# A change to a kernel

A Trainium2 kernel in raw Bass. Each change is traced through the code before it is run; then its result is given, and at the end why.

## The inputs

From the reference program:

~~~python
D_MODEL = 1024
BATCH = 1
SEQ = 512
DEPTH = 2
N_MIXERS = 2
HEAD_DIM = 64
ROPE_THETA = 10000.0
NORM_EPS = 1e-6
NSA_HEADS = 16
NSA_KV_HEADS = 4
CMP_LEN = 32
CMP_STRIDE = 16
CMP_HIDDEN = 256
SLC_LEN = 64
SLC_TOPK = 16
WIN_LEN = 512
FORCE_BONUS = 1e4
SLC_Q_CHUNK = 16
NSA_IN_DIM = NSA_HEADS * HEAD_DIM + 6 * NSA_KV_HEADS * HEAD_DIM + 3 * NSA_HEADS
SWA_HEADS = 16
SWA_KV_HEADS = 2
SWA_WINDOW = 128
SWA_IN_DIM = SWA_HEADS * HEAD_DIM + 2 * SWA_KV_HEADS * HEAD_DIM
Q_BLOCK = 128
D_FF = 2816
CONV_WIDTH = 3
N_A = (DEPTH + 1) // 2
N_B = DEPTH // 2
N_MIXERS_2 = 4
ROPE_THETA_2 = 500000.0
LN_EPS = 1e-5
RMS_EPS = 1e-6
MAX_POS_OFFSET = 4096
DIFF_HEADS = 8
DIFF_HEAD_DIM = 64
FOX_HEADS = 16
FOX_HEAD_DIM = 64
MLA_HEADS = 16
MLA_NOPE = 64
MLA_ROPE = 32
MLA_V = 64
MLA_Q_RANK = 384
MLA_KV_RANK = 256
MOBA_HEADS = 16
MOBA_HEAD_DIM = 64
MOBA_BLOCK = 256
MOBA_TOPK = 3
MOBA_Q_CHUNK = 32
PARTIAL_ROT = 64 // 4
DEEPNORM_ALPHA = (2 * DEPTH) ** 0.25
def setup_inputs(seed=0):
    out = dict(first_inputs(seed))
    for name, value in second_inputs(seed + 1).items():
        if name != "x":
            out[name + "_2"] = value
    return out
def setup_inputs(seed=0):
    import zlib
    import numpy as np
    out = dict(_drawn_inputs(seed))
    spreads = {}
    factors = {'nsa_cmp_pe': 5.905,
     'nsa_gate_b': 3.392,
     'swa_sinks': 2.851,
     'ffn_conv_b': 3.724,
     'norm_mix': 5.32,
     'norm_final': 2.709,
     'diff_lambda_q1_2': 200.0,
     'diff_lambda_q2_2': 8.0,
     'diff_lambda_k2_2': 8.0,
     'diff_subln_g_2': 117.378,
     'ffn_conv_b_2': 8.0,
     'swa_b_o': 8.0,
     'diff_lambda_k1_2': 8.0}
    for name, (base, spread) in spreads.items():
        noise = np.random.default_rng([zlib.crc32(name.encode()), seed]).standard_normal(out[name].shape)
        drawn = base * np.exp(spread * noise) if base else spread * noise
        out[name] = __import__('jax').numpy.asarray(drawn.astype(out[name].dtype))
    for name, factor in factors.items():
        out[name] = (out[name] * factor).astype(out[name].dtype)
    return out
~~~

## The kernel

This version passes the check below. Parts that the changes do not touch are left out, as marked.

~~~python
from contextlib import ExitStack
import numpy as np
import concourse.bass as bass
from concourse import mybir
F32 = mybir.dt.float32
F32R = mybir.dt.float32r
I32 = mybir.dt.int32
ALU = mybir.AluOpType
ACT = mybir.ActivationFunctionType
AX = mybir.AxisListType
P = 128
S = 512
D = 1024
KT = D // P
QT = S // P
# ... lines 16 to 41 left out
                  ("gate_b", 1), ("subln", 1), ("b_f", 1), ("lam", 4 * HD), ("pe", 2 * 2 * 16),
                  ("w2", 2 * 2 * HD), ("inv_freq", 1), ("sign", 1), ("valid", 1)]:
    PARAM[_name] = PARAM_N
    PARAM_N += _n
MIX, FFN, FINAL, LN1G, LN1B, LN2G, LN2B = 0, 2, 4, 5, 7, 9, 11
# ... lines 47 to 52 stand in the diff
CAUSAL = dict(
    k0=[0, 0, 0, 0], w=[128, 256, 384, 512], off=[0, 128, 384, 768],
    groups=[(4, 0, 512), (5, 512, 512), (6, 1024, 256)],
    blocks=[(0, 0, 0, 512), (1, 1, 512, 384), (3, 1, 896, 128), (2, 2, 1024, 256)],
)
# ... lines 58 to 87 left out
        before = next(z for z in range(8) if sum(CMP_AFTER[:z + 1]) > y)
# ... lines 89 to 139 left out
def four_layers(nc, x_in, stream, params, consts, positions, out, forget_rows):
    layers = plan()
    with ExitStack() as ctx:
        def sb(name, shape, dt=F32):
            return ctx.enter_context(nc.sbuf_tensor(name, shape, dt))
        def sem(name):
            return ctx.enter_context(nc.semaphore(name))
        X = sb("X", [P, KT * S])
# ... lines 148 to 154 left out
        WK = sb("WK", [P, 6, S])
# ... lines 156 to 160 left out
        ONE_F = sb("ONE_F", [P, P])
        ONE_R = sb("ONE_R", [P, P], F32R)
        PR = sb("PR", [P, PARAM_N])
        ST = sb("ST", [P, 5, QT])
        SC = sb("SC", [P, 38])
        GT = sb("GT", [P, 48 * QT])
        NM = sb("NM", [P, 2, 4])
        SM = sb("SM", [P, 2, 4])
# ... lines 169 to 188 left out
        MV = shaped("MV", o + 32768, [2, QT, 2, P], F32R)
# ... lines 190 to 213 left out
        GV = shaped("GV", o + 32768, [2, QT, 4, P], F32R)
# ... lines 215 to 230 left out
        PS = ctx.enter_context(nc.psum_tensor("PS", [P, 8, S], F32))
# ... lines 232 to 245 left out
        x_updated = sem("x_updated")
        consts_ready = sem("consts_ready")
        angles_ready = sem("angles_ready")
        tables_ready = sem("tables_ready")
# ... lines 250 to 263 stand in the diff
        h_lo = [sem("h_lo_even"), sem("h_lo_odd")]
        gate_act = sem("gate_act")
        gate_pe = sem("gate_pe")
        gate_done = sem("gate_done")
        q_out = {k: sem(f"q_out_{k}") for k in LAYERS[:3]}
# ... lines 269 to 339 left out
        def tile(buf, t, off=0, n=S, p0=0, p1=P):
            if isinstance(t, int):
                return buf[p0:p1, t * S + off:t * S + off + n]
            return buf[p0:p1, bass.ds(t * S + off, n)]
# ... lines 344 to 356 left out
            def link(self, ins):
                self.sig(ins)
                self.wait()
# ... lines 360 to 364 left out
        def normalised(k, t):
            return WK[:, t % 4] if NORMS[k][0] == "rms" else tile(X, t)
        block = ctx.enter_context(nc.Block())
        @block.sync
        def _(sp):
            for j in range(KT // 2):
                sp.dma_start(X[:, 2 * j * S:2 * (j + 1) * S], x_in[:, 2 * j * S:2 * (j + 1) * S]
# ... lines 372 to 410 left out
            for t in range(KT):
                sp.wait_ge(normed, 3 * KT + t + 1)
                sp.dma_start(out[:, t * S:(t + 1) * S], tile(X, t)).then_inc(out_landed, 16)
            sp.wait_ge(out_landed, 16 * KT)
        @block.gpsimd
        def _(pool):
            pool.wait_ge(ones_ready, 1)
            def split_one(c, i=0):
# ... lines 419 to 421 left out
                ones = SC[:, SC_ONE:SC_ONE + 1].to_broadcast([P, 32])
# ... lines 423 to 425 left out
                pool.tensor_tensor(WL[:, w], raw[:, w], hi.bitcast(F32), ALU.subtract
                                   ).then_inc(chunk_split, 1)
            def split_spare(n, kind):
                first, hi, low = spare[kind]
                pool.wait_ge(spare_landed, 16 * (n + 1))
                ones = SC[:, SC_ONE:SC_ONE + 1].to_broadcast([P, 32])
# ... lines 432 to 434 left out
                pool.tensor_tensor(low[:], first[:], hi[:].bitcast(F32), ALU.subtract).then_inc(spare_split, 1)
            def split(c, end):
                loops = (end - c) // SLOTS
                if loops > 1:
                    with pool.Fori(0, loops) as i:
                        for y in range(SLOTS):
                            split_one(c + y, i)
# ... lines 442 to 448 stand in the diff
                                       ).then_inc(h_lo[1], 1)
            def merged(n, q):
                kind = q["kind"]
                c = q["proj_chunk"] + (7 if kind == "fox" else 6)
                last = q["out_chunk"] + SPARE_TILE
                def scale(m, b):
                    pool.wait_ge(m_factor, before("m_factor", kind) + m + 1)
                    for t in range(QT):
# ... lines 457 to 468 left out
                def k_rest(u, c):
# ... lines 470 to 475 left out
                    pool.tensor_tensor(MKL[0:HD, y, 0], RQ[0:HD, 1], MKH[0:HD, y, 0].bitcast(F32), ALU.subtract)
                    pool.tensor_tensor(MKL[HD:P, y, 1], RQ[HD:P, 1], MKH[HD:P, y, 1].bitcast(F32), ALU.subtract
                                       ).then_inc(k_lo, 1)
                    pool.wait_ge(k_lo, before("k_lo", kind) + u + 1)
                def squares_rest(u):
                    pool.wait_ge(post_hi, u + 1)
                    pool.tensor_tensor(SQL[:], SQ[:], SQH[:].bitcast(F32), ALU.subtract).then_inc(post_lo, 1)
                def out_rest(t):
                    pool.wait_ge(out_hi, before("out_hi", kind) + t + 1)
                    pool.tensor_tensor(tile(HL, t), O[:, t], tile(HH, t).bitcast(F32), ALU.subtract
                                       ).then_inc(out_lo, 1)
                if kind == "fox":
                    split(q["proj_chunk"] + 3, c)
                    for u in range(8):
# ... lines 490 to 493 left out
                        scale(2 * u, 0)
# ... lines 495 to 498 left out
                        scale(2 * u + 1, 1)
# ... lines 500 to 505 left out
                else:
# ... lines 507 to 512 left out
                    for u in range(7):
# ... lines 514 to 516 left out
                        scale(u, 0)
# ... lines 518 to 528 left out
                    scale(7, 0)
# ... lines 530 to 541 left out
            def grouped(n, q):
# ... lines 543 to 545 left out
                def scale(m):
                    pool.wait_ge(m_factor, before("m_factor", kind) + m + 1)
                    for t in range(QT):
# ... lines 549 to 557 left out
                def out_rest(t):
                    pool.wait_ge(out_hi, before("out_hi", kind) + t + 1)
                    pool.tensor_tensor(tile(HL, t), O[:, t], tile(HH, t).bitcast(F32), ALU.subtract
# ... lines 561 to 564 left out
                def add_sines(u):
# ... lines 566 to 569 left out
                    pool.tensor_tensor(WK[:, 1], WK[:, 3], WK[:, 2], ALU.add).then_inc(q_roped[kind], 1)
                def rest_q(u, m):
# ... lines 572 to 577 left out
                    pool.tensor_tensor(MQ[0:HD, y, 0], WK[0:HD, 1], WK[0:HD, 5], ALU.subtract)
                    pool.tensor_tensor(MQ[HD:P, y, 1], WK[HD:P, 1], WK[HD:P, 5], ALU.subtract).then_inc(q_lo, 1)
# ... lines 580 to 586 left out
                for m in range(8 * per):
# ... lines 588 to 599 left out
                    if nsa or i == 0:
                        scale(m)
# ... lines 602 to 614 left out
            for n, q in enumerate(layers):
                split(done, q["proj_chunk"] + 3)
                norm_lo(2 * n)
                done = q["gu_chunk"] + 3
                if q["kind"] in MERGED:
                    merged(n, q)
# ... lines 621 to 626 stand in the diff
                high, low = (WH[:, w], WL[:, w]) if isinstance(w, int) else spare[w][1:]
                for k in range(n_k):
                    h = high[:, (k0 + k) * P:(k0 + k + 1) * P]
                    l = low[:, (k0 + k) * P:(k0 + k + 1) * P]
                    pe.matmul(to, h, his[k], start=start and k == 0, stop=False)
# ... lines 632 to 643 left out
            def sums(to, squares):
                for b in range(QT):
                    last = pe.matmul(to(b), squares[:, b * P:(b + 1) * P], ONE_F[:, 0:1], start=True, stop=True)
                return last
            h_his = [tile(HH, k) for k in range(KT)]
            h_los = [tile(HL, k) for k in range(KT)]
            def h_wait(k_norm):
                return lambda k: pe.wait_ge(h_lo[k % 2], KT // 2 * k_norm + k // 2 + 1)
            def keep_busy(bank, n):
                for _ in range(n):
# ... lines 654 to 684 stand in the diff
                kind, c0, nsa = q["kind"], q["proj_chunk"], q["kind"] == "nsa"
                maps, steps, shape, per = MAPS[kind], SCORE_STEPS[kind], SHAPE[kind], PER_PAIR[kind]
                ns, ng = len(steps), len(shape["groups"])
                def proj(part, y=0, k0=0, k1=CT):
                    c = c0 + chunk_at(kind, part, y)
# ... lines 690 to 695 left out
                def turn_v(i):
# ... lines 697 to 699 left out
                    for b in range(QT):
# ... lines 701 to 747 left out
                def scores_cmp(u):
                    if u == 0:
                        pe.wait_ge(cmp_stored, 1)
                    for t in range(QT):
# ... lines 752 to 758 left out
                def turn_cmp(u):
                    pe.wait_ge(c_scaled, u + 1)
                    for t in range(QT):
# ... lines 762 to 836 left out
                if nsa:
# ... lines 838 to 856 left out
                    for b in range(QT):
# ... lines 858 to 908 left out
            def merged(n, q, k_norm):
# ... lines 910 to 914 left out
                def turn_v(u):
                    x = 3 * u + (3 if fox else 2)
                    pe.wait_ge(mv_out, before("mv_out", kind) + u + 1)
                    for b in range(QT):
# ... lines 919 to 1081 left out
                keep_busy(2, 8)
# ... lines 1083 to 1097 left out
            def out_project(n, q):
                c = q["out_chunk"] - 1
                for t in range(SPARE_TILE + 1, OUT_TILES):
                    if t >= 6:
                        pe.wait_ge(x_updated, 2 * KT * n + t - 3)
# ... lines 1103 to 1169 left out
                norm(kn + 1)
                feed_forward(n, q)
            norm(8)
        @block.scalar
        def _(act):
# ... lines 1175 to 1181 stand in the diff
                    else:
# ... lines 1183 to 1196 stand in the diff
                    if kind == "ln":
                        act.wait_ge(normed, KT * (k - 5) + t + 1)
                    act.activation(tile(HH, t), normalised(k, t), ACT.Copy).then_inc(h_hi, 1)
                for t in range(KT):
                    act.wait_ge(scaled_x, KT * k + t + 1)
                    if kind == "ln":
                        act.activation(tile(X, t), WK[:, t % 4], ACT.Identity, scale=param("norms", gain * KT + t),
                                       bias=param("norms", bias * KT + t)).then_inc(normed, 1)
# ... lines 1205 to 1208 left out
                if kind == "ln":
                    hi(KT - 1)
            def grouped(n, q):
# ... lines 1212 to 1217 left out
                def evac_k(r, part, y):
# ... lines 1219 to 1223 left out
                    else:
                        act.activation(WK[:, r % 2], bank, ACT.Identity, bias=param("b_qkv", 8)).then_inc(k_out[kind], 1)
                def evac_q(u):
# ... lines 1227 to 1231 left out
                    if nsa:
                        act.activation(WK[:, 0], bank, ACT.Copy, scale=0.125).then_inc(q_out[kind], 1)
                    else:
                        act.activation(WK[:, 0], bank, ACT.Identity, bias=SC[:, SC_BIAS + u:SC_BIAS + u + 1], scale=0.125
# ... lines 1236 to 1248 left out
                def evac_v(i, part, y):
# ... lines 1250 to 1254 left out
                    else:
                        act.activation(WK[:, 4], bank, ACT.Identity, bias=param("b_qkv", 9)).then_inc(mv_out, 1)
                def first_v(i):
                    act.wait_ge(mv_turned, before("mv_turned", kind) + i + 1)
                    b, v = divmod(i, 2)
                    act.activation(GV[:, b, :, 2 * v:2 * v + 2, 0:HD],
                                   PS[:, 4 + i % 2].rearrange("p (t h d) -> p t h d", t=QT, h=2), ACT.Copy
# ... lines 1262 to 1275 left out
                def exps(m, s):
                    act.wait_ge(m_max, before("m_max", kind) + ns * m + s + 1)
                    b = m % 2
                    for t, a in steps[s]:
                        w, o = shape["w"][t], shape["off"][t]
                        last = act.activation(GP[:, b, o:o + w], PS[:, (ns * m + s) % 3, a:a + w], ACT.Exp,
                                              bias=NM[:, b, t:t + 1], accum_out=SM[:, b, t:t + 1])
                    last.then_inc(m_probs, 1)
                def sink(m):
                    act.activation(ES[:, m % 2], NM[:, m % 2], ACT.Exp, bias=param("sinks", m)).then_inc(sink_ready, 1)
                def exp_cmp(u):
                    act.wait_ge(c_shift, u + 1)
                    act.activation(CS[:], CS[:], ACT.Exp).then_inc(c_probs, 1)
# ... lines 1289 to 1301 left out
                def scale_odd(m):
                    act.wait_ge(m_factor, before("m_factor", kind) + m + 1)
                    for t in range(QT):
                        a, w = shape["off"][t], shape["w"][t]
                        last = act.activation(GP[:, 1, a:a + w], GP[:, 1, a:a + w], ACT.Copy, scale=RR[:, 1, t:t + 1])
# ... lines 1307 to 1319 left out
                if nsa:
# ... lines 1321 to 1332 left out
                    act.activation(WK[0:48, 5], bank[0:48], ACT.Sigmoid, bias=param("gate_b", 0, 1, 0, 48)
# ... lines 1334 to 1352 left out
                    act.preload_act_table(ACT.Exp)
                else:
                    act.preload_act_table(ACT.Exp)
# ... lines 1356 to 1401 left out
            def merged(n, q):
# ... lines 1403 to 1411 left out
                def plain_q(u):
                    bank, y = tile_of(3 * u + 1), u % 2
                    act.activation(MQ[0:HD, y, 0], bank[0:HD], ACT.Copy, scale=0.125)
                    act.activation(MQ[HD:P, y, 1], bank[HD:P], ACT.Copy, scale=0.125)
                    act.activation(MQ1[0:HD, y, 0], bank[0:HD], ACT.Copy, scale=0.125)
                    act.activation(MQ1[HD:P, y, 1], bank[HD:P], ACT.Copy, scale=0.125).then_inc(q_hi, 1)
# ... lines 1418 to 1428 left out
                def evac_q(u):
# ... lines 1430 to 1432 left out
                    act.activation(WK[:, 0], bank, ACT.Copy, scale=0.125).then_inc(q_out[kind], 1)
# ... lines 1434 to 1448 left out
                def v_first(u):
# ... lines 1450 to 1452 left out
                    if fox:
                        to, src = MV[:, y, :, :, 0:HD], bank.rearrange("p (t h d) -> p t h d", t=QT, h=2)
                    else:
                        to, src = MV[:, y, :, 0], bank.rearrange("p (t d) -> p t d", t=QT)
                    act.activation(to, src, ACT.Copy).then_inc(mv_hi, 1)
                def exps(m, b):
                    for step, bank in enumerate(TILES_OF_BANK):
                        act.wait_ge(m_max, before("m_max", kind) + 3 * m + step + 1)
                        for t in TILES_OF_BANK[bank]:
                            a, w, o = SCORE_AT[t][1], CAUSAL["w"][t], CAUSAL["off"][t]
                            last = act.activation(MP[:, b, o:o + w], PS[:, bank, a:a + w], ACT.Exp, bias=NM[:, b, t:t + 1],
# ... lines 1464 to 1483 left out
                if fox:
                    act.preload_act_table(ACT.Exp)
                    bank = tile_of(0)
                    act.activation(WK[0:16, 0], bank[0:16], ACT.Identity, bias=param("b_f", 0, 1, 0, 16)
# ... lines 1488 to 1490 left out
                    own.link(act.activation(WK[0:16, 2], WK[0:16, 1], ACT.Exp, scale=-1.0))
                    act.activation(WK[0:16, 3], WK[0:16, 2], ACT.Ln, bias=1.0).then_inc(forget_act, 1)
                    plain_k(0)
                    act.preload_act_table(ACT.Exp)
# ... lines 1495 to 1534 left out
                act.preload_act_table(ACT.Exp)
                act.wait_ge(lam_dve, 1)
                act.activation(SC[:, SC_LAM + 2:SC_LAM + 4], SC[:, SC_LAM:SC_LAM + 2], ACT.Exp).then_inc(lam_act, 1)
# ... lines 1538 to 1542 left out
                def square(u):
                    if u:
                        act.wait_ge(post_sum, u)
                    act.activation(SQ[:], O[:, u], ACT.Square).then_inc(post_sq, 1)
                    act.wait_ge(post_sq, u + 1)
                    act.activation(SQH[:], SQ[:], ACT.Copy).then_inc(post_hi, 1)
                def root(u):
                    if u not in (6, 7):
                        act.preload_act_table(ACT.Sqrt)
# ... lines 1552 to 1558 left out
                    act.activation(RD[:, u % 2], sums, ACT.Sqrt, bias=SC[:, SC_EPS:SC_EPS + 1], scale=1.0 / P
# ... lines 1560 to 1567 left out
                for u in range(8):
# ... lines 1569 to 1584 left out
                    if more:
                        if u >= 2:
                            root(u - 2)
                            act.preload_act_table(ACT.Exp)
# ... lines 1589 to 1611 left out
            def feed_forward(n, q):
                c = q["gu_chunk"]
                act.preload_act_table(ACT.Silu)
                with act.Fori(0, FT // 2) as i:
                    for y in range(2):
# ... lines 1617 to 1619 left out
                        act.activation(WK[:, y], PS[:, 2 * y], ACT.Identity, scale=param("conv", cw + 2),
                                       bias=param("conv", cw + 3)).then_inc(conv_first, 1)
                        act.wait_ge(conv_done, i * 2 + (n * FT + y + 1))
                        act.activation(WK[:, 2 + y], WK[:, y], ACT.Silu).then_inc(silu_done, 1)
            def angles():
                act.wait_ge(angles_ready, 1)
                act.activation(RS[:], WK[:, 2], ACT.Sin)
                act.activation(RC[:], WK[:, 3], ACT.Sin, scale=-1.0, bias=SC[:, SC_HALF_PI:SC_HALF_PI + 1]
# ... lines 1628 to 1647 left out
        def _(dve):
# ... lines 1649 to 1651 left out
            def split(src, hi, lo):
                own.link(dve.tensor_copy(hi, src))
                return dve.tensor_tensor(lo, src, hi.bitcast(F32), ALU.subtract)
            def diagonals(to, factors):
                return dve.tensor_tensor(to.rearrange("p (b c) -> p b c", b=QT), IDF[:].unsqueeze(1).to_broadcast([P, QT, P]),
                                         factors.unsqueeze(2).to_broadcast([P, QT, P]), ALU.mult)
            def accumulate(k, t):
                if t == 0 or t == KT - 1:
                    return
                if NORMS[k][0] == "ln":
                    dve.wait_ge(x_updated, KT * (k - 1) + t + 1)
                    if t > 1:
                        dve.wait_ge(x_added, (KT - 2) * (k - 5) + t - 1)
                    dve.tensor_tensor(WK[:, 5], WK[:, 5] if t > 1 else tile(X, 0), tile(X, t), ALU.add
                                      ).then_inc(x_added, 1)
                dve.wait_ge(squared, KT * k + t + 1)
                if t > 1:
                    dve.wait_ge(added, (KT - 2) * k + t - 1)
                dve.tensor_tensor(WK[:, 4], WK[:, 4] if t > 1 else WK[:, 0], WK[:, t % 2], ALU.add
                                  ).then_inc(added, 1)
            def norm(k):
                kind, gain, bias = NORMS[k]
                def centre(t):
# ... lines 1675 to 1696 stand in the diff
                for t in range(KT):
# ... lines 1698 to 1706 stand in the diff
                    else:
                        if t >= 4:
                            dve.wait_ge(h_lo[t % 2], KT // 2 * k + (t - 4) // 2 + 1)
                        dve.scalar_tensor_tensor(out=normalised(k, t), in0=tile(X, t),
                                                 scalar=param("norms", gain * KT + t), in1=PS[:, 3],
# ... lines 1712 to 1714 left out
                if kind == "ln" and k < 8:
                    lo(KT - 2)
            def grouped(n, q):
# ... lines 1718 to 1730 left out
                def rope(src, to, out_of, done, k):
# ... lines 1732 to 1736 left out
                    dve.tensor_tensor(to, WK[:, 3], WK[:, 2], ALU.add).then_inc(done, 1)
# ... lines 1738 to 1745 left out
                def rest_k(x):
                    dve.wait_ge(k_hi, before("k_hi", kind) + x + 1)
                    dve.tensor_tensor(GKL[HD:P, 2 * x], O[0:HD, 4 + x], GKH[0:HD, 2 * x].bitcast(F32), ALU.subtract)
                    dve.tensor_tensor(GKL[0:HD, 2 * x + 1], O[HD:P, 4 + x], GKH[HD:P, 2 * x + 1].bitcast(F32), ALU.subtract
                                      ).then_inc(k_lo, 1)
                def first_rope():
                    if nsa:
                        rope(WK[:, 0], WK[:, 1], q_out[kind], q_roped[kind], 1)
                    else:
# ... lines 1755 to 1758 left out
                        dve.tensor_tensor(WK[:, 1], WK[:, 3], WK[:, 2], ALU.add).then_inc(q_roped[kind], 1)
                        dve.wait_ge(q_roped[kind], 1)
                def first_rest():
                    dve.wait_ge(q_first, before("q_first", kind) + 1)
                    dve.tensor_tensor(MQ[0:HD, 0, 0], WK[0:HD, 1], WK[0:HD, 5], ALU.subtract)
                    dve.tensor_tensor(MQ[HD:P, 0, 1], WK[HD:P, 1], WK[HD:P, 5], ALU.subtract).then_inc(q_lo, 1)
                def rest_v(i):
                    dve.wait_ge(mv_hi, before("mv_hi", kind) + i + 1)
                    b, v = divmod(i, 2)
                    dve.tensor_tensor(GV[:, b, :, 2 * v:2 * v + 2, HD:P],
                                      PS[:, 4 + i % 2].rearrange("p (t h d) -> p t h d", t=QT, h=2),
                                      GV[:, b, :, 2 * v:2 * v + 2, 0:HD].bitcast(F32), ALU.subtract).then_inc(mv_lo, 1)
                def blocks(kv):
# ... lines 1772 to 1776 left out
                    for g in range(GROUPS):
                        a, z = HD * (g % 2), HD * (g % 2) + HD
                        src = O[a:z, 2 * kv + g // 2].rearrange("p (n l q) -> p l n q", l=8, q=2)
                        for par in range(2):
                            dst = BLK[HD * par:HD * par + HD, :].rearrange("p (l c) -> p l c", l=16)
                            for lh in range(2):
                                pe_col = (kv * 2 + par) * 16 + 8 * lh
                                pe_part = param("pe", pe_col, 8, a, z).unsqueeze(2).to_broadcast([HD, 8, NCMP - 1])
                                last = dve.tensor_tensor(dst[:, 8 * lh:8 * lh + 8, g * NCMP:g * NCMP + NCMP - 1],
                                                         src[:, :, lh:lh + NCMP - 1, par], pe_part, ALU.add)
# ... lines 1787 to 1791 left out
                def gates():
                    dve.wait_ge(gate_pe, 1)
                    own.link(dve.tensor_copy(GT[:].rearrange("p (c t) -> p c t", t=QT),
                                             PS[:, 3, 0:QT * 48].rearrange("p (t c) -> p c t", t=QT)))
                    g0 = GT[:].rearrange("p (h b t) -> p h b t", b=3, t=QT)[:, :, 0, 0]
# ... lines 1797 to 1802 left out
                def cmp_rest():
# ... lines 1804 to 1807 left out
                    dve.tensor_tensor(low[HD:P, :, 0], keys[:, :, 0], high[0:HD, :, 0], ALU.subtract)
                    dve.tensor_tensor(low[0:HD, :, 1], keys[:, :, 1], high[0:HD, :, 1], ALU.subtract)
                    for g in range(GROUPS):
                        a, h = g * NCMP, g % 2 * NCMP
                        for z in (h, HD + h):
                            last = dve.tensor_tensor(VC[z:z + NCMP, g, HD:P], PS[a:a + NCMP, 5, 0:HD],
                                                     VC[a:a + NCMP, g, 0:HD].bitcast(F32), ALU.subtract)
                    last.then_inc(cmp_stored, 1)
                def maxima(m):
                    b = m % 2
                    for s, places in enumerate(steps):
# ... lines 1819 to 1821 left out
                        for t, a in places:
                            last = dve.tensor_reduce(NM[:, b, t:t + 1], PS[:, (ns * m + s) % 3, a:a + shape["w"][t]], AX.X,
# ... lines 1824 to 1829 left out
                        dve.tensor_scalar(two, two, SC[:, SC_SINK + m:SC_SINK + m + 1], None, ALU.min
                                          ).then_inc(m_max, 1)
                def factor(m):
# ... lines 1833 to 1835 left out
                    if nsa:
                        k = QT * (3 * (2 * u + h) + 1 + x)
                        own.link(dve.reciprocal(RR[:, b], SM[:, b]))
                        dve.tensor_tensor(RR[:, b], RR[:, b], GT[:, k:k + QT], ALU.mult).then_inc(m_factor, 1)
                    else:
                        dve.wait_ge(sink_ready, m + 1)
                        own.link(dve.tensor_tensor(SM[:, b], SM[:, b], ES[:, b], ALU.add))
                        dve.reciprocal(RR[:, b], SM[:, b]).then_inc(m_factor, 1)
                def shift_cmp(u):
# ... lines 1845 to 1847 left out
                    mask = MSK[:, 2].bitcast(F32).rearrange("p (t n) -> p t n", t=QT).unsqueeze(2)
                    own.link(dve.tensor_tensor(CS[:].rearrange("p (t h n) -> p t h n", t=QT, h=2),
                                               PS[:, bank_at(kind, "q", u), 0:2 * P].rearrange("p (t h n) -> p t h n", t=QT, h=2),
                                               mask.to_broadcast([P, QT, 2, NCMP]), ALU.add))
                    own.link(dve.tensor_reduce(CM[:], cmp3, AX.X, ALU.max))
                    dve.tensor_tensor(cmp3, cmp3, CM[:].unsqueeze(2).to_broadcast([P, 8, NCMP]), ALU.subtract
                                      ).then_inc(c_shift, 1)
                def factor_cmp(u):
                    dve.wait_ge(c_probs, u + 1)
                    own.link(dve.tensor_reduce(CM[:], cmp3, AX.X, ALU.add))
                    own.link(dve.reciprocal(CF[:], CM[:]))
                    by_head = CF[:].rearrange("p (t h) -> p h t", h=2)
                    gate = GT[:].rearrange("p (h b t) -> p h b t", b=3, t=QT)[:, 2 * u:2 * u + 2, 0]
                    dve.tensor_tensor(by_head, by_head, gate, ALU.mult).then_inc(c_factor, 1)
                def turned_cmp_rest(u):
                    dve.wait_ge(c_hi, u + 1)
                    dve.tensor_tensor(PTC[HD:P], PS[0:HD, bank_at(kind, "q", u)], PTC[0:HD].bitcast(F32), ALU.subtract
                                      ).then_inc(c_lo, 1)
                def turned_rest(m, gs):
                    for g in gs:
                        bank, place, width = shape["groups"][g]
                        dve.wait_ge(m_hi, before("m_hi", kind) + ng * m + g + 1)
                        dve.tensor_tensor(GTL[:, place:place + width], PS[:, TURN_BANK[g], 0:width],
                                          GTH[:, place:place + width].bitcast(F32), ALU.subtract).then_inc(m_lo, 1)
                def total(head):
                    a, z = HD * (head % 2), HD * (head % 2) + HD
                    dve.wait_ge(m_part, before("m_part", kind) + head + 1)
                    dve.tensor_tensor(O[a:z, head // 2], PS[a:z, AV_BANK], WK[a:z, 4], ALU.add).then_inc(m_out, 1)
# ... lines 1876 to 1899 left out
                else:
                    own.link(dve.tensor_scalar(SC[:, SC_SINK:SC_SINK + HEADS], param("sinks", 0, HEADS), -1.0, None, ALU.mult))
# ... lines 1902 to 1939 left out
            def merged(n, q):
# ... lines 1941 to 1951 left out
                def plain_q(u):
                    bank, y = PS[:, proj_bank(3 * u + 1)], u % 2
                    dve.wait_ge(q_hi, before("q_hi", kind) + u + 1)
                    dve.scalar_tensor_tensor(out=MQ[HD:P, y, 0], in0=bank[0:HD], scalar=0.125,
                                             in1=MQ[0:HD, y, 0].bitcast(F32), op0=ALU.mult, op1=ALU.subtract)
                    dve.scalar_tensor_tensor(out=MQ[0:HD, y, 1], in0=bank[HD:P], scalar=0.125,
                                             in1=MQ[HD:P, y, 1].bitcast(F32), op0=ALU.mult, op1=ALU.subtract
                                             ).then_inc(q_lo, 1)
                def forget():
# ... lines 1961 to 1970 left out
                    own.link(dve.tensor_tensor(z, WK[0:16, 3], z, ALU.subtract))
                    own.link(dve.tensor_tensor_scan(WK[0:16, 2], WK[0:16, 1], z, 0.0, ALU.mult, ALU.add))
                    plain_k(0)
                    split(WK[0:16, 2], FRH[:], FRL[:]).then_inc(forget_dve, 1)
                def plain_k(u):
                    bank, y = PS[:, proj_bank(3 * u + 2)], u % 2
                    dve.wait_ge(k_hi, before("k_hi", kind) + u + 1)
                    dve.tensor_tensor(MKL[0:HD, y, 0], bank[0:HD], MKH[0:HD, y, 0].bitcast(F32), ALU.subtract)
                    dve.tensor_tensor(MKL[HD:P, y, 1], bank[HD:P], MKH[HD:P, y, 1].bitcast(F32), ALU.subtract
                                      ).then_inc(k_lo, 1)
                def rope(u, y, out_of, cosines, start, done):
# ... lines 1982 to 1985 left out
                    dve.tensor_tensor(RQ[:, y], RQ[:, y], WK[:, 2], ALU.add).then_inc(done, 1)
# ... lines 1987 to 1991 left out
                def rest_q(u):
                    y = u % 2
                    dve.wait_ge(q_hi, before("q_hi", kind) + u + 1)
                    dve.tensor_tensor(MQ[HD:P, y, 0], RQ[0:HD, 0], MQ[0:HD, y, 0].bitcast(F32), ALU.subtract)
                    dve.tensor_tensor(MQ[0:HD, y, 1], RQ[HD:P, 0], MQ[HD:P, y, 1].bitcast(F32), ALU.subtract
                                      ).then_inc(q_lo, 1)
                def v_rest(u):
# ... lines 1999 to 2001 left out
                    if fox:
                        to, hi = MV[:, y, :, :, HD:P], MV[:, y, :, :, 0:HD]
                        src = bank.rearrange("p (t h d) -> p t h d", t=QT, h=2)
                    else:
                        to, hi, src = MV[:, y, :, 1], MV[:, y, :, 0], bank.rearrange("p (t d) -> p t d", t=QT)
                    dve.tensor_tensor(to, src, hi.bitcast(F32), ALU.subtract).then_inc(mv_lo, 1)
                def maxima(m, b):
                    for step, bank in enumerate(TILES_OF_BANK):
                        dve.wait_ge(m_scores, before("m_scores", kind) + 3 * m + step + 1)
                        for t in TILES_OF_BANK[bank]:
                            a, w = SCORE_AT[t][1], CAUSAL["w"][t]
                            last = dve.tensor_reduce(NM[:, b, t:t + 1], PS[:, bank, a:a + w], AX.X, ALU.max, negate=True)
                        last.then_inc(m_max, 1)
                def factor(m, b, done):
                    dve.wait_ge(m_probs, before("m_probs", kind) + 3 * m + 3)
                    dve.reciprocal(RR[:, b], SM[:, b]).then_inc(m_factor, done)
                def mix(u):
                    dve.wait_ge(m_probs, before("m_probs", kind) + 6 * u + 6)
                    own.link(dve.reciprocal(RR[:, 1], SM[:, 1]))
                    own.link(dve.tensor_scalar(RR[:, 1], RR[:, 1], SC[:, SC_LAM + 4:SC_LAM + 5], None, ALU.mult))
# ... lines 2022 to 2024 left out
                    for t in range(QT):
                        a, w = CAUSAL["off"][t], CAUSAL["w"][t]
                        last = dve.scalar_tensor_tensor(out=PC[:, a:a + w], in0=MP[:, 1, a:a + w], scalar=RR[:, 1, t:t + 1],
                                                        in1=MP[:, 0, a:a + w], op0=ALU.mult, op1=ALU.add)
                    last.then_inc(m_mixed, 1)
                def turned_rest(m, gs):
                    for g in gs:
                        place, width = CAUSAL["groups"][g][1], TURN_WIDTH[g]
                        dve.wait_ge(m_hi, before("m_hi", kind) + 3 * m + g + 1)
                        dve.tensor_tensor(MTL[:, place:place + width], PS[:, TURN_BANK[g], 0:width],
                                          MTH[:, place:place + width].bitcast(F32), ALU.subtract).then_inc(m_lo, 1)
                def total(m):
                    a, z = HD * (m % 2), HD * (m % 2) + HD
                    dve.wait_ge(m_part, before("m_part", kind) + m + 1)
                    dve.tensor_tensor(O[a:z, m // 2], PS[a:z, AV_BANK], WK[a:z, 2], ALU.add).then_inc(m_out, 1)
# ... lines 2040 to 2071 left out
                def normalise(u):
                    dve.wait_ge(post_root, u + 1)
                    dve.reciprocal(RD[:, u % 2], RD[:, u % 2]).then_inc(post_inverse, 1)
                    dve.wait_ge(post_inverse, u + 1)
                    dve.scalar_tensor_tensor(out=O[:, u], in0=O[:, u], scalar=SC[:, SC_GAIN:SC_GAIN + 1],
# ... lines 2077 to 2102 left out
            def lambdas():
# ... lines 2104 to 2106 left out
                dve.tensor_reduce(SC[:, SC_LAM:SC_LAM + 2], prod, AX.X, ALU.add).then_inc(lam_dve, 1)
                dve.wait_ge(lam_act, 1)
                own.link(dve.tensor_tensor(SC[:, SC_LAM + 4:SC_LAM + 5], SC[:, SC_LAM + 3:SC_LAM + 4],
                                           SC[:, SC_LAM + 2:SC_LAM + 3], ALU.subtract))
                own.link(dve.tensor_scalar(SC[:, SC_LAM + 4:SC_LAM + 5], SC[:, SC_LAM + 4:SC_LAM + 5],
                                           -LAMBDA_INIT, None, ALU.add))
                own.link(dve.tensor_scalar(SC[:, SC_GAIN:SC_GAIN + 1], param("subln"), 1.0 - LAMBDA_INIT, None, ALU.mult))
            def residual(n, q, bank, t):
                if n >= 2:
                    return dve.scalar_tensor_tensor(out=tile(X, t), in0=tile(X, t), scalar=ALPHA, in1=PS[:, bank],
                                                    op0=ALU.mult, op1=ALU.add)
                return dve.tensor_tensor(tile(X, t), tile(X, t), PS[:, bank], ALU.add)
            def out_project(n, q):
                c = q["out_chunk"]
                for t in range(OUT_TILES):
# ... lines 2122 to 2128 left out
                    if q["kind"] == "swa":
                        last = dve.scalar_tensor_tensor(out=tile(X, t), in0=PS[:, bank], scalar=param("b_o", t),
                                                        in1=tile(X, t), op0=ALU.add, op1=ALU.add)
                    else:
                        last = residual(n, q, bank, t)
                    last.then_inc(x_updated, 1)
            def feed_forward(n, q):
                c = q["gu_chunk"]
                with dve.Fori(0, FT // 2) as i:
                    own.enter(i, 4)
                    for y in range(2):
# ... lines 2140 to 2142 left out
                        own.link(dve.scalar_tensor_tensor(out=WK[:, y, 1:S], in0=PS[:, 2 * y, 0:S - 1],
                                                          scalar=param("conv", cw + 1), in1=WK[:, y, 1:S],
                                                          op0=ALU.mult, op1=ALU.add))
                        dve.scalar_tensor_tensor(out=WK[:, y, 2:S], in0=PS[:, 2 * y, 0:S - 2],
                                                 scalar=param("conv", cw), in1=WK[:, y, 2:S],
                                                 op0=ALU.mult, op1=ALU.add).then_inc(conv_done, 1)
# ... lines 2149 to 2153 left out
                        dve.tensor_tensor(tile(GL, f), WK[:, 4 + y], tile(GH, f).bitcast(F32), ALU.subtract
                                          ).then_inc(g_ready, 1)
                    own.leave(FT // 2)
            def down(n, q):
                for half in range(2):
                    for m in range(4):
# ... lines 2160 to 2166 left out
                        residual(n, q, 4 - 4 * half + m, t).then_inc(x_updated, 1)
            def angles():
# ... lines 2169 to 2177 left out
                own.link(dve.tensor_scalar(WK[:, 1], WK[:, 0], 1.0 / two_pi, nearest, ALU.mult, ALU.add))
                own.link(dve.tensor_scalar(WK[:, 1], WK[:, 1], -nearest, None, ALU.add))
                for cc in (c1, c2, c3):
                    own.link(dve.scalar_tensor_tensor(out=WK[:, 0], in0=WK[:, 1], scalar=-cc, in1=WK[:, 0],
                                                      op0=ALU.mult, op1=ALU.add))
# ... lines 2183 to 2192 left out
            dve.memset(SC[:, SC_HALF_PI:SC_HALF_PI + 1], float(np.pi / 2)).then_inc(ones_ready, 1)
# ... lines 2194 to 2359 left out
~~~

## The check

Each version is built for the chip and then run in the instruction-level simulator with its race detector on. The run must end, and the outputs must be finite and agree with the reference within bounds. A version can fail by a data race, a semaphore race, a deadlock, NaN or inf, wrong values, a read of memory that it has not written, or a refusal by the build. The simulator fills memory that was never written with NaN and refuses most reads of bytes that still belong to an earlier tile. The race detector takes semaphore waits and drains, with what follows from them, as order. Queue order serves between TensorE's matmuls and transposes, except in the row-tile case below; on another engine it does not order a compute instruction's write after an earlier compute instruction's read, whatever the distance. It also counts as data races, when nothing orders them, two engines on one PSUM bank and 32-partition quadrant, reads included; two matmuls from different row tiles of one tiling mode into one bank and quadrant; and two Pool instructions in which different Q7 cores both read or both write the same 16 partitions, the cores being counted from each operand's start partition. A wait on an engine's compute instruction covers its earlier compute instructions. Most reads of SBUF or PSUM bytes last written under another tensor's name are refused, padding included.

## Change 1, to the kernel above

~~~diff
--- before.py
+++ after.py
@@ -47,6 +47,7 @@
 NORMS = [("rms", MIX, None), ("rms", FFN, None), ("rms", MIX + 1, None), ("rms", FFN + 1, None),
          ("final", FINAL, None),
          ("ln", LN1G, LN1B), ("ln", LN2G, LN2B), ("ln", LN1G + 1, LN1B + 1), ("ln", LN2G + 1, LN2B + 1)]
+CENTRED_BY_DVE = 5
 C_COS, C_SIN, C_ID, C_DIAG, C_PREV, C_CMP = 0, S, 2 * S, 2 * S + P, 2 * S + 2 * P, 2 * S + 3 * P
 CONST_N = 2 * S + 4 * P
 SC_HALF_PI, SC_BIAS, SC_SINK, SC_LAM, SC_GAIN, SC_EPS, SC_ONE = 0, 1, 9, 25, 32, 34, 36
@@ -250,14 +251,15 @@
         squared = sem("squared")
         added = sem("added")
         x_added = sem("x_added")
-        x_summed = sem("x_summed")
+        mean_squared = sem("mean_squared")
+        mean_kept = sem("mean_kept")
         variances = sem("variances")
         summed = sem("summed")
-        rooted = sem("rooted")
-        diag_ready = sem("diag_ready")
+        logged = sem("logged")
         scale_ready = sem("scale_ready")
         means_ready = sem("means_ready")
         centred = sem("centred")
+        centred_pool = sem("centred_pool")
         scaled_x = sem("scaled_x")
         normed = sem("normed")
         h_hi = sem("h_hi")
@@ -442,7 +444,13 @@
                     c += loops * SLOTS
                 for c in range(c, end):
                     split_one(c)
+            def centre_late(k):
+                if NORMS[k][0] == "ln":
+                    pool.wait_ge(mean_kept, k - 4)
+                    for t in range(CENTRED_BY_DVE, KT):
+                        pool.tensor_tensor(tile(X, t), tile(X, t), WK[:, 4], ALU.add).then_inc(centred_pool, 1)
             def norm_lo(k):
+                centre_late(k)
                 for t in range(1, KT, 2):
                     pool.wait_ge(h_hi, KT * k + t + 1)
                     pool.tensor_tensor(tile(HL, t), normalised(k, t), tile(HH, t).bitcast(F32), ALU.subtract
@@ -621,6 +629,7 @@
                 else:
                     grouped(n, q)
             split(done, N_CHUNKS)
+            centre_late(8)
         @block.tensor
         def _(pe):
             def products(w, to, his, los, n_k=CT, start=True, stop=True, k0=0):
@@ -654,31 +663,16 @@
                     pe.matmul(PS[:, bank, 0:3 * P], IDR[:], MSK[:].rearrange("p a b -> p (a b)"), start=True, stop=True)
             def norm(k):
                 ln = NORMS[k][0] == "ln"
-                if k:
-                    pe.wait_ge(x_updated, KT * (k - 1) + 4)
-                    keep_busy(7, 12)
                 if ln:
                     pe.wait_ge(x_added, (KT - 2) * (k - 4))
                     pe.matmul(PS[:, 2], ONE_F[:], WK[:, 5], start=True, stop=False)
                 pe.wait_ge(added, (KT - 2) * (k + 1))
-                for b in range(QT):
-                    pe.matmul(PS[:, 4 + b, 0:1], WK[:, 4, b * P:(b + 1) * P], ONE_F[:, 0:1], start=True, stop=False)
+                pe.matmul(PS[:, 4], ONE_F[:], WK[:, 4], start=True, stop=False)
                 if ln:
                     pe.wait_ge(x_updated, KT * k)
-                    for b in range(QT):
-                        pe.matmul(PS[:, 1, b:b + 1], WK[:, 5, b * P:(b + 1) * P], ONE_F[:, 0:1], start=True, stop=False)
-                        last = pe.matmul(PS[:, 1, b:b + 1], tile(X, KT - 1, b * P, P), ONE_F[:, 0:1], start=False, stop=True)
-                    last.then_inc(x_summed, 1)
+                    pe.matmul(PS[:, 2], ONE_F[:], tile(X, KT - 1), start=False, stop=True).then_inc(means_ready, 1)
                 pe.wait_ge(squared, KT * (k + 1))
-                for b in range(QT):
-                    last = pe.matmul(PS[:, 4 + b, 0:1], WK[:, 1, b * P:(b + 1) * P], ONE_F[:, 0:1], start=False, stop=True)
-                last.then_inc(summed, 1)
-                if ln:
-                    pe.matmul(PS[:, 2], ONE_F[:], tile(X, KT - 1), start=False, stop=True).then_inc(means_ready, 1)
-                if k:
-                    keep_busy(0, 4 if ln else 6)
-                pe.wait_ge(diag_ready, k + 1)
-                pe.matmul(PS[:, 3], ONE_F[:], WK[:, 5], start=True, stop=True).then_inc(scale_ready, 1)
+                pe.matmul(PS[:, 4], ONE_F[:], WK[:, 1], start=False, stop=True).then_inc(summed, 1)
                 if 0 < k < 8:
                     keep_busy(0, 18 if ln else 12)
             def grouped(n, q, k_norm):
@@ -1175,7 +1169,7 @@
             own = Steps(act, act_step)
             def norm(k):
                 kind, gain, bias = NORMS[k]
-                act.preload_act_table(ACT.Sqrt)
+                act.preload_act_table(ACT.Ln)
                 for t in range(KT):
                     if k == 0:
                         act.wait_ge(x_landed[t // 2], 16)
@@ -1183,14 +1177,19 @@
                         act.wait_ge(x_updated, KT * (k - 1) + t + 1)
                     if t >= 2:
                         act.wait_ge(added, (KT - 2) * k + max(t - 2, 1))
-                    act.activation(WK[:, t % 2], tile(X, t), ACT.Square).then_inc(squared, 1)
+                    act.activation(WK[:, t % 2], tile(X, t), ACT.Square, scale=D ** -0.5).then_inc(squared, 1)
                 if kind == "ln":
+                    act.wait_ge(means_ready, k - 4)
+                    act.wait_ge(added, (KT - 2) * (k + 1))
+                    act.activation(WK[:, 0], PS[:, 2], ACT.Square, scale=1.0 / D).then_inc(mean_squared, 1)
+                    act.activation(WK[:, 4], PS[:, 2], ACT.Copy, scale=-1.0 / D).then_inc(mean_kept, 1)
                     act.wait_ge(variances, k - 4)
-                    act.activation(ST[:, 0], ST[:, 3], ACT.Sqrt, bias=SC[:, SC_EPS + 1:SC_EPS + 2]).then_inc(rooted, 1)
+                    act.activation(WK[:, 5], WK[:, 5], ACT.Ln, bias=SC[:, SC_EPS + 1:SC_EPS + 2]).then_inc(logged, 1)
                 else:
                     act.wait_ge(summed, k + 1)
-                    act.activation(ST[:, 0], PS[:, 4:8, 0], ACT.Sqrt, bias=SC[:, SC_EPS:SC_EPS + 1], scale=1.0 / D
-                                   ).then_inc(rooted, 1)
+                    act.activation(WK[:, 5], PS[:, 4], ACT.Ln, bias=SC[:, SC_EPS:SC_EPS + 1]).then_inc(logged, 1)
+                act.wait_ge(logged, k + 1)
+                act.activation(PS[:, 3], WK[:, 5], ACT.Exp, scale=-0.5).then_inc(scale_ready, 1)
                 def hi(t):
                     if k == 8:
                         return
@@ -1675,22 +1674,17 @@
                     dve.scalar_tensor_tensor(out=tile(X, t), in0=PS[:, 2], scalar=-1.0 / D, in1=tile(X, t),
                                              op0=ALU.mult, op1=ALU.add).then_inc(centred, 1)
                 if kind == "ln":
-                    dve.wait_ge(x_summed, k - 4)
-                    own.link(dve.tensor_scalar(ST[:, 2], PS[:, 1, 0:QT], 1.0 / D, None, ALU.mult))
-                    own.link(dve.tensor_tensor(ST[:, 4], ST[:, 2], ST[:, 2], ALU.mult))
+                    dve.wait_ge(mean_squared, k - 4)
                     dve.wait_ge(summed, k + 1)
-                    own.link(dve.scalar_tensor_tensor(out=ST[:, 3], in0=PS[:, 4:8, 0], scalar=1.0 / D, in1=ST[:, 4],
-                                                      op0=ALU.mult, op1=ALU.subtract))
-                    dve.tensor_scalar(ST[:, 3], ST[:, 3], 0.0, None, ALU.max).then_inc(variances, 1)
-                    dve.wait_ge(means_ready, k - 4)
-                dve.wait_ge(rooted, k + 1)
-                own.link(dve.reciprocal(ST[:, 1], ST[:, 0]))
-                diagonals(WK[:, 5], ST[:, 1]).then_inc(diag_ready, 1)
+                    own.link(dve.scalar_tensor_tensor(out=WK[:, 5], in0=WK[:, 0], scalar=-1.0, in1=PS[:, 4],
+                                                      op0=ALU.mult, op1=ALU.add))
+                    dve.tensor_scalar(WK[:, 5], WK[:, 5], 0.0, None, ALU.max).then_inc(variances, 1)
                 def lo(t):
                     dve.wait_ge(h_hi, KT * k + t + 1)
                     dve.tensor_tensor(tile(HL, t), normalised(k, t), tile(HH, t).bitcast(F32), ALU.subtract
                                       ).then_inc(h_lo[0], 1)
                 if kind == "ln":
+                    dve.wait_ge(mean_kept, k - 4)
                     centre(0)
                     centre(1)
                 dve.wait_ge(scale_ready, k + 1)
@@ -1698,9 +1692,12 @@
                     if kind == "ln":
                         if t >= 4:
                             dve.wait_ge(normed, KT * (k - 5) + t - 3)
-                        dve.wait_ge(centred, KT * (k - 5) + t + 1)
+                        if t < CENTRED_BY_DVE:
+                            dve.wait_ge(centred, CENTRED_BY_DVE * (k - 5) + t + 1)
+                        else:
+                            dve.wait_ge(centred_pool, (KT - CENTRED_BY_DVE) * (k - 5) + t - CENTRED_BY_DVE + 1)
                         dve.tensor_tensor(WK[:, t % 4], tile(X, t), PS[:, 3], ALU.mult).then_inc(scaled_x, 1)
-                        if t < KT - 2:
+                        if t + 2 < CENTRED_BY_DVE:
                             centre(t + 2)
                         if t % 2 == 0 and t and k < 8:
                             lo(t - 2)
~~~

### Trace

1. Hunks in order.
 - `CENTRED_BY_DVE = 5` is added.
 - Semaphores: `x_summed`, `rooted` and `diag_ready` go; `mean_squared`, `mean_kept`, `logged` and `centred_pool` come.
 - Pool gains `centre_late(k)`: X tiles 5..7 plus `WK[:, 4]`. It runs at the head of `norm_lo` and once for k=8.
 - PE: sums of squares become full-bank sums in bank 4. The bank 1 sums, the per-token columns in banks 4..7, the PE write of bank 3 and two `keep_busy` calls go.
 - ACT: the Square is scaled by `D ** -0.5`. Mean squared goes to `WK[:, 0]`, minus the mean to `WK[:, 4]`. Ln goes to `WK[:, 5]`, Exp to `PS[:, 3]`.
 - DVE: variance is a full tile in `WK[:, 5]`; it centres only tiles 0..4; the waits for tiles 5..7 move to `centred_pool`.

2. Arithmetic. The Square scale is 1/32, so bank 4 holds sum(x²)/D in every partition, because `ONE_F[:]` is the stationary operand. For rms, Ln(bank 4 + eps) then Exp(-0.5·) gives rsqrt(mean square + eps), as Sqrt and reciprocal did. For ln, bank 2 holds sum(x), `scale=1.0 / D` under Square gives mean², and the DVE line computes -mean² + bank 4. It is clipped at 0, and eps enters in the Ln bias, so the argument stays positive. Minus the mean comes from `scale=-1.0 / D`, and Pool adds it. The values agree with the old form up to fp32 rounding and the table error. The Trainium skill's page on ScalarE activation LUTs says exp is not fp32-exact, but the fox and softmax paths already use Exp and Ln, and a relative error near 1e-5 in a norm factor is small.

3. Operand legality. ACT writes fp32 to PSUM, which the Trainium skill's PSUM page allows. The DVE line has one PSUM input (`in1=PS[:, 4]`) and one from SBUF. Pool's operands are X and WK, both SBUF. Each PE output is one bank, 512 fp32. The groups open together lie in banks 2 and 4, so neither start clears the other.

4. Does the ACT write of `WK[:, 4]` overrun PE's read of it? PE order for ln: bank 2 from `WK[:, 5]`, wait `added`, bank 4 from `WK[:, 4]`, wait `x_updated`, bank 2 from X tile 7 with `means_ready`. ACT waits `means_ready` k-4 (k=5: 1; k=8: 4), and that increment follows the `WK[:, 4]` read on PE. DVE's accumulations of `WK[:, 4]` are covered by `added` 6(k+1). Closed by `act.wait_ge(means_ready, k - 4)`.

5. `WK[:, 0]`: its last square is t=6, read by DVE's accumulate(6), which is the sixth `added`. ACT waits for 6(k+1) before writing the mean squared. DVE reads it after `mean_squared`, and overwrites `WK[:, 0]` at t=0 of the scaling only after `scale_ready`, which follows `variances`. `WK[:, 1]`, the square of tile 7, is read by PE before `summed`, and `scale_ready` follows that too.

6. `WK[:, 5]`. In ln, PE's read precedes `means_ready`, so it precedes `mean_squared`, on which DVE waits before its variance write. The clip is separated by `own.link`. ACT's in-place Ln waits `variances`; Exp waits `logged` k+1, one increment per norm for k=0..8. In rms, ACT writes `WK[:, 5]` after `summed`, which follows `added`, covering everything DVE did before (the feed-forward reads of `WK[:, 4 + y]` included). The next norm's `x_added` write on DVE comes after its own wait on `scale_ready`, so Exp's read is finished.

7. PSUM banks. Bank 3 now has ACT as writer. Earlier residual reads of it by DVE, tile 7 included, are behind ACT's own wait on `x_updated` for t=7. Earlier PE writes are behind `summed`, directly in rms and through `variances` in ln. DVE reads it after `scale_ready`. Bank 2: ACT reads it twice after `means_ready`; DVE's `centre(0)` follows `mean_kept`, so the two readers never overlap. PE meanwhile writes only bank 4, then bank 0. Bank 4: DVE (ln) or ACT (rms) reads after `summed`; PE's next products need h, downstream of `scale_ready`.

8. Does the dropped `pe.wait_ge(x_updated, KT * (k - 1) + 4)` leave something open? It goes with `keep_busy(7, 12)`. The bank 4 write waits for `added` 6(k+1): accumulate(6) needs `squared` 8k+7, which needs `x_updated` 8(k-1)+7. The old sums wrote banks 4..7 at the same point, so the set shrank. The bank 2 start waits for the sixth `x_added`, itself behind `x_updated` 8(k-1)+7. The remaining `keep_busy(0, …)` follows `squared` 8(k+1), so all residuals are done. The out-projection's bank numbers are left out, but these waits cover tiles 0..6 for any bank and all eight for bank 0.

9. Could Pool's in-place write of X tiles 5..7 race? Readers of those tiles: ACT Square (before `mean_kept` on ACT), DVE's `x_added` sums (before PE's wait and hence `means_ready`), PE's tile 7 read (which carries `means_ready`). Pool waits `mean_kept` k-4. Pool's own earlier `norm_lo` reads of tiles 5 and 7 in the previous norm are ordered through `h_lo`, PE and DVE's later residuals. After it, DVE waits `centred_pool`, and ACT's write of X waits `scaled_x`. `WK[:, 4]` is next written by engines behind the eighth `scaled_x`, so behind Pool's third add.

10. Counts. `centred`: centre(0), centre(1), then t=0,1,2 call centre(2..4), five per norm; the wait is 5(k-5)+t+1, k=6 t=4 giving 10. `centred_pool`: three per norm; k=5 t=5 waits 1, t=7 waits 3; k=8 t=7 waits 12 of 12. Single producers throughout, so no mixed increments.

11. Does Pool reach `centre_late` in time? DVE's t=5 now depends on it, as do `normed` and the later `h_hi`. For k=5..7 it stands where `norm_lo` stood, and `centre_late` waits only on `mean_kept`. PE needs the odd `h_lo` from that same `norm_lo` before it can finish any chunk of the next projection, so the splits ahead of it cannot have needed such progress. For k=8 the call follows `split(done, N_CHUNKS)`; PE consumes all chunks before `norm(8)`, so those splits finish. The position of `norm_lo(2n+1)` is in left-out lines. No cycle shows.

12. Same-engine order on DVE: centre writes X tiles 0..4 that DVE read in accumulate. Queue order alone would not serve, but `x_added` → PE → `means_ready` → ACT → `mean_kept` → DVE does. `SC_EPS` is the same bias as before; at k=0 it is behind `summed`, which is behind DVE's queue.

13. Weighing: no fault is found in the printed lines. The riskiest new access is Pool's read of `WK[:, 4]` with its in-place write of X tiles 5..7; `pool.wait_ge(mean_kept, k - 4)` before and the `centred_pool` wait after close it. What remains is unseen lines and table accuracy. The forecast is that the version passes.

Verdict before the run: it passes the check (chance of passing: 85 in 100).

### Result

The version passed the check. It also gave the right result on a Trainium2 chip.

## Why change 1 passed

A near version failed with a data race:

~~~text
PsumBankConflict: PSUM bank conflict (core 0): Activation READ(PS) and the earlier DVE READ(PS) both use PSUM bank 2, partitions 0-31, and nothing orders them: the earlier instruction is DVE instruction #1301 and engine Activation is only synchronized with DVE instructions through #1300.
[cut]
~~~

From that version to this one:

~~~diff
--- before.py
+++ after.py
@@ -1183,5 +1183,4 @@
                     act.wait_ge(added, (KT - 2) * (k + 1))
                     act.activation(WK[:, 0], PS[:, 2], ACT.Square, scale=1.0 / D).then_inc(mean_squared, 1)
-                    act.wait_ge(summed, k + 1)
                     act.activation(WK[:, 4], PS[:, 2], ACT.Copy, scale=-1.0 / D).then_inc(mean_kept, 1)
                     act.wait_ge(variances, k - 4)
@@ -1676,6 +1675,4 @@
                                              op0=ALU.mult, op1=ALU.add).then_inc(centred, 1)
                 if kind == "ln":
-                    dve.wait_ge(means_ready, k - 4)
-                    centre(0)
                     dve.wait_ge(mean_squared, k - 4)
                     dve.wait_ge(summed, k + 1)
@@ -1688,4 +1685,6 @@
                                       ).then_inc(h_lo[0], 1)
                 if kind == "ln":
+                    dve.wait_ge(mean_kept, k - 4)
+                    centre(0)
                     centre(1)
                 dve.wait_ge(scale_ready, k + 1)
~~~

PSUM bank 2 is the likeliest place to break. It holds the sum of x and has two readers on different engines: ACT, in `act.activation(WK[:, 0], PS[:, 2], ACT.Square, scale=1.0 / D)` and in the Copy into `WK[:, 4]`, and DVE, in `centre`, whose `in0` is `PS[:, 2]`. The stated check and the Trainium skill's PSUM page both count two engines on one bank and quadrant as a conflict, reads included.

The passing version puts `dve.wait_ge(mean_kept, k - 4)` before `centre(0)`. `mean_kept` is incremented by the Copy, ACT's second and last read of bank 2 in that norm, and a wait covers ACT's earlier Square as well. So all five DVE centrings come after both ACT reads.

In the near version DVE waited only for `means_ready` and ran `centre(0)` at once, while ACT began its Square on the same `means_ready`. The message reports an ACT read of bank 2 against an earlier DVE read, #1301, with ACT synchronised only through #1300. #1301 is likely `centre(0)`, and #1300 likely the residual of tile 7, which ACT reaches through `x_updated`. The message does not say which ACT read it is; the Square is likely. There `centre(1)` was likewise not behind `mean_kept`; that pair alone was not run.

The trace in hindsight. Step 7 decided it: "DVE's `centre(0)` follows `mean_kept`, so the two readers never overlap". That is the order the near version lacked. Recounted: `centred` reaches 10 at k=6, t=4, and `centred_pool` 12 at k=8, t=7. Step 13 named Pool's access to `WK[:, 4]` and X as the riskiest, though the near failure was bank 2; its closing lines hold too. Steps 8 and 11 rested partly on left-out lines (out-projection banks, the second `norm_lo` of a layer), and step 2's "near 1e-5" was an estimate. The pass settles deadlock and accuracy in the simulator, and the chip run gave the right result.

To carry over. To carry over a rule: when a change gives a second engine a read of a PSUM bank, check that each read by one engine is ordered by semaphore waits or drains and what follows from them, one way or the other, against each read of that bank and the same 32-partition quadrant by the other engine, because two unordered reads alone count as a conflict.
